# Two-layer modulated trunk: gated linear attention, windowed attentions and MLP

A Trainium2 kernel in Tile, and a series of changes to it. Each change is traced through the code, then its result is given.

The kernel runs two layers over 384 tokens held as eight feature tiles, each layer a mixer of three attention branches followed by an MLP. Work is cut into units: a unit loads a 1024-column weight tile into `raw`, splits it into `whi` and `wlo` for three-term matmuls, and evacuates PSUM accumulators of tag `mm`. Modulation columns, except layer 0's first 16 (from `mod_first`), come from `mod_units`, which accumulate `w_mod` chunks into two `macc` tiles and reduce them through `fold`; `weave` inserts these units among the mixer and MLP units. Attention and gated linear attention run as generators between units. Tile derives all semaphores from the order in which the code is traced, and slots of each tag are handed out in that order too.

## The inputs

The reference program's inputs, by name, type and shape:

~~~text
x_prompt: float32 [1, 128, 1024]
x_sample: float32 [1, 256, 1024]
state_gla: float32 [1, 2, 2, 4, 64, 128]
cache_swa_k: float32 [1, 2, 128, 2, 64]
cache_swa_v: float32 [1, 2, 128, 2, 64]
cache_na_k: float32 [1, 2, 128, 8, 64]
cache_na_v: float32 [1, 2, 128, 8, 64]
c: float32 [1, 1024]
c_ctx: float32 [1024]
w_mod: float32 [2, 1024, 6144]
b_mod: float32 [2, 6144]
norm1: float32 [2, 1024]
norm2: float32 [2, 1024]
w_in: float32 [2, 1024, 6944]
w_a2_f: float32 [2, 16, 256]
b_a_f: float32 [2, 256]
w_a2_b: float32 [2, 16, 256]
b_a_b: float32 [2, 256]
gla_onorm: float32 [2, 128]
qn_swa: float32 [2, 64]
kn_swa: float32 [2, 64]
sink_swa: float32 [2, 8]
qn_na: float32 [2, 64]
kn_na: float32 [2, 64]
rpb_na: float32 [2, 8, 15, 31]
w_pa: float32 [2, 512, 1024]
w_pb: float32 [2, 512, 1024]
w_pc: float32 [2, 512, 1024]
w_o: float32 [2, 1024, 1024]
w_fc1: float32 [2, 1024, 4096]
w_fc2: float32 [2, 4096, 1024]
~~~

## The kernel

This version passes the check below. Parts that the changes do not touch are left out, as marked.

~~~python
from contextlib import ExitStack
import numpy as np
import concourse.bass as bass
import concourse.tile as tile
from concourse import mybir
from concourse._compat import with_exitstack
F32 = mybir.dt.float32
F32R = mybir.dt.float32r
U8 = mybir.dt.uint8
I32 = mybir.dt.int32
AF = mybir.ActivationFunctionType
ALU = mybir.AluOpType
AX = mybir.AxisListType
D = 1024
KT = 8
T = 384
DEPTH = 2
HID = 4096
EPS = 1e-6
BIG = 1.0e30
LEVELS = (64, 32, 16, 8, 4, 2, 1)
OFF = dict(aq=0, ak=256, av=512, ar=1024, al=1536, bq=1568, bk=2080, bv=2208, cq=2336, ck=2848, cv=3360)
GOFF = dict(a=3872, b=4896, c=5920)
CONDS = ((0, slice(0, 128)), (1, slice(128, 384)))
_PAR = [("c", 16)]
# ... lines 26 to 28 left out
PAR = {}
# ... lines 30 to 33 left out
NPAR = _o
@with_exitstack
def trunk_kernel(ctx: ExitStack, tc: tile.TileContext, A: dict):
    nc = tc.nc
    PSUM = bass.MemoryType.PSUM
    pers = ctx.enter_context(tc.tile_pool(name="pers", bufs=1))
    wpool = ctx.enter_context(tc.tile_pool(name="wpool", bufs=3))
    small = ctx.enter_context(tc.tile_pool(name="small", bufs=4))
    npool = ctx.enter_context(tc.tile_pool(name="npool", bufs=1))
    pmm = ctx.enter_context(tc.tile_pool(name="pmm", bufs=4, space=PSUM))
    pbx = ctx.enter_context(tc.tile_pool(name="pbx", bufs=2, space=PSUM))
    dram = ctx.enter_context(tc.tile_pool(name="dram", bufs=1, space=bass.MemoryType.DRAM))
    def act(out, in_, func=AF.Copy, **kw):
        return nc.scalar.activation(out=out, in_=in_, func=func, **kw)
    def behind(later, earlier):
        tc.add_manual_dep(getattr(later, "ins", later), getattr(earlier, "ins", earlier).name,
                          mybir.DependencyInfo(mybir.DependencyClass.NoSync, mybir.DependencyReason.DATA), reason="issue order")
    def tt(out, a, b, op):
        nc.vector.tensor_tensor(out=out, in0=a, in1=b, op=op)
    def stt(out, a, s, b, op0, op1):
        nc.vector.scalar_tensor_tensor(out=out, in0=a, scalar=s, in1=b, op0=op0, op1=op1)
    def ts(out, a, s1, op0, s2=None, op1=None):
        if op1 is None:
            nc.vector.tensor_scalar(out, a, s1, None, op0=op0)
        else:
            nc.vector.tensor_scalar(out, a, s1, s2, op0=op0, op1=op1)
    def mm(out, lhsT, rhs, start=True, stop=True):
        nc.tensor.matmul(out, lhsT, rhs, start=start, stop=stop)
    def bx2(name):
        return pbx.tile([128, 2, 512], F32, tag="bx", name=name)
    def bank(t, b, shape):
        n = int(np.prod(shape[1:]))
        v = t[0:shape[0], b, 0:n]
        return v if len(shape) == 2 else v.rearrange("p (a b) -> p a b", b=shape[2])
    def bx(shape, name):
        return bank(bx2(name), 0, shape)
    def mid(ap, n):
        p, m = ap.shape
        return ap.rearrange("p (o m) -> p o m", o=1).to_broadcast([p, n, m])
    def last(ap, n):
        p, m = ap.shape
        return ap.rearrange("p (m o) -> p m o", o=1).to_broadcast([p, m, n])
    def load(name, shape, dt=F32):
        t = pers.tile(shape, dt, name=name)
        nc.sync.dma_start(out=t, in_=A[name])
        return t
    par = load("par", [128, NPAR])
    ident = load("ident", [128, 128])
    def P(n):
        return par[:, PAR[n]]
    xt = {}
    def alloc_x(ct):
        return pers.tile([128, T], F32, tag=f"x{ct}", name=f"x{ct}")
    xdram = dram.tile([D, T], F32, name="xdram")
    def load_x(ct, src):
        xt[ct] = alloc_x(ct)
        nc.sync.dma_start(out=xt[ct], in_=src[ct * 128:(ct + 1) * 128, :])
    ones = pers.tile([128, 1], F32, name="ones")
    nc.vector.memset(ones, 1.0)
    sT = pers.tile([128, KT, 32], F32, name="sT")
    nc.gpsimd.memset(sT, 0.0)
    fold = pers.tile([128, 32], F32, name="fold")
    nc.vector.tensor_reduce(out=fold, in_=ident.rearrange("p (b i) -> p i b", i=32), axis=AX.X, op=ALU.add)
    th = small.tile([128, 16], F32, tag="s16", name="th")
    act(th, P("c"), AF.Tanh, scale=0.5)
    stt(th, th, 1.0, P("c"), ALU.add, ALU.mult)
    ts(sT[:, :, 0:2], th.rearrange("p (k c) -> p k c", c=2), 0.5, ALU.mult)
    consts = {}
    def late_consts():
        consts["swam"] = load("swam", [128, 2, T])
        for name, shape in (("lvl", [128, len(LEVELS) * 32]), ("colok", [128, 64])):
            r = wpool.tile([128, 1024], F32, tag="raw", name="mraw", bufs=NRAW)[:, :shape[1]]
            nc.sync.dma_start(out=r, in_=A[name])
            consts[name] = pers.tile(shape, U8, name=name)
            nc.vector.tensor_copy(consts[name], r)
        consts["lvl"] = consts["lvl"].rearrange("p (l t) -> p l t", t=32)
        consts["rope"] = load("rope", [128, 2, 2, 64])
        consts["tb"] = []
        for i in range(2):
            t_ = pers.tile([128, 640], F32, name=f"tb{i}")
            nc.gpsimd.memset(t_, 0.0)
            nc.gpsimd.memset(t_[:, 128:512], -BIG)
            consts["tb"].append(t_)
    def rstd(ss, n, inv):
        xe = small.tile([128, 32], F32, tag="rx", name="rx", bufs=2)[:, :n]
        y = small.tile([128, 32], F32, tag="ry", name="ry", bufs=2)[:, :n]
        t = small.tile([128, 32], F32, tag="rt", name="rt", bufs=2)[:, :n]
        ts(xe, ss, inv, ALU.mult, EPS, ALU.add)
        ts(y.bitcast(I32), xe.bitcast(I32), -0.5, ALU.mult, 1597463007.0, ALU.add)
        for _ in range(3):
            tt(t, y, y, ALU.mult)
            stt(t, t, -0.5, xe, ALU.mult, ALU.mult)
            stt(y, t, 1.5, y, ALU.add, ALU.mult)
        return y
    class Unit:
        alloc = None
        pre = None
        def __init__(self, srcs, comp, split=True, needs=()):
            self.srcs, self.comp, self.split, self.needs = srcs, comp, split, needs
        def load(self):
            if self.alloc:
                self.raw = self.alloc()
            else:
                self.raw = wpool.tile([128, 1024], F32, tag="raw", name="raw", bufs=NRAW)
            for dst, src in self.srcs:
                nc.sync.dma_start(out=dst(self.raw), in_=src)
        def cut(self):
            if not self.split:
                return
            self.hi = wpool.tile([128, 1024], F32R, tag="whi", name="whi", bufs=NHI)
            self.lo = wpool.tile([128, 1024], F32R, tag="wlo", name="wlo", bufs=NHI)
            n = self.n
            act(self.hi[:, :n], self.raw[:, :n])
            tt(self.lo[:, :n], self.raw[:, :n], self.hi[:, :n], ALU.subtract)
    units = []
    def add_unit(srcs, comp, n=1024, split=True, needs=()):
        u = Unit(srcs, comp, split, needs)
        u.n = n
        units.append(u)
    modcol = [pers.tile([128, 48, 2], F32, name=f"modcol{l}") for l in range(DEPTH)]
    a1 = [pers.tile([128, KT, 2], F32, name=f"a1_{l}") for l in range(DEPTH)]
    a2 = [pers.tile([128, KT, 2], F32, name=f"a2_{l}") for l in range(DEPTH)]
    g1 = [pers.tile([128, KT, 2], F32, name=f"g1_{l}") for l in range(DEPTH)]
    mdst = {}
    def mod_cols(l, acc, n, pt, dst, bias):
        for i in range(n):
            nc.tensor.transpose(pt[:, i, :], acc[:, i * 128:(i + 1) * 128], ident)
        v = pt.rearrange("p n (j r) -> p n r j", j=4)[:, :, 0:2, :]
        nc.vector.tensor_reduce(out=dst, in_=v, axis=AX.X, op=ALU.add)
        tt(dst, dst, last(bias, 2), ALU.add)
    def mod_done(l, cc):
        if cc in (3, 9):
            d, n = (a1, f"n1{l}") if cc == 3 else (a2, f"n2{l}")
            stt(d[l], modcol[l][:, 4 * cc - 4:4 * cc + 4, :], 1.0, last(P(n), 2), ALU.add, ALU.mult)
        if cc == 5:
            ts(g1[l], modcol[l][:, 16:24, :], 0.5, ALU.mult)
    def mod_units(l, cc, alloc, tmp, raw_alloc=None):
        w = A["w_mod"][l].rearrange("(k p) n -> p k n", p=128)
        out = []
        for u in range(4):
            def comp(un, u=u):
                if u == 0:
                    mdst["acc"] = [alloc(c) for c in range(2)]
                acc = mdst["acc"]
                for i in range(2):
                    kt = 2 * u + i
                    wv = un.raw[:, i * 512:(i + 1) * 512]
                    if kt == 0:
                        ts(acc[0], wv, sT[:, 0, 0:1], ALU.mult)
                        act(acc[1], wv, AF.Copy, scale=sT[:, 0, 1:2])
                    else:
                        stt(acc[0], wv, sT[:, kt, 0:1], acc[0], ALU.mult, ALU.add)
                        act(wv, wv, AF.Copy, scale=sT[:, kt, 1:2])
                        nc.gpsimd.tensor_tensor(out=acc[1], in0=wv, in1=acc[1], op=ALU.add)
                if u == 3:
                    part = small.tile([128, 32], F32, tag="part", name="part", bufs=2)
                    for c in range(2):
                        tr = tmp()
                        nc.vector.transpose(tr, acc[c])
                        nc.vector.tensor_reduce(out=part[:, 16 * c:16 * c + 16], in_=tr.rearrange("p (b j) -> p b j", j=32),
                                                axis=AX.X, op=ALU.add)
                    pv = part.rearrange("p (c q a) -> p a q c", c=2, a=4)
                    ps = bx([128, 4, 2], "md")
                    for a in range(4):
                        mm(ps[32 * a:32 * a + 32], fold, pv[:, a])
                    c4 = slice(4 * cc, 4 * cc + 4)
                    tt(modcol[l][:, c4, :], ps, last(P(f"bm{l}")[:, c4], 2), ALU.add)
                    mod_done(l, cc)
            src = w[:, 2 * u:2 * u + 2, cc * 512:(cc + 1) * 512]
            un = Unit([(lambda r: r.rearrange("p (k n) -> p k n", k=2), src)], comp, split=False)
            un.n = 1024
            un.alloc = raw_alloc
            out.append(un)
        return out
    def mod_first(kt, raws, acc_alloc):
        w = A["w_mod"][0].rearrange("(k p) n -> p k n", p=128)
        class U:
            needs, n, pre = (), 0, None
            def load(self):
                self.raw = []
                for s_ in range(2):
                    r = raws(s_)
                    nc.sync.dma_start(out=r, in_=w[:, :, s_ * D + kt * 128:s_ * D + kt * 128 + 128])
                    self.raw.append(r)
            def cut(self):
                pass
            def comp(self, _):
                ps = mdst["first"][:, 0:2, :]
                for s_ in range(2):
                    for k in range(KT):
                        j = k % 4
                        mm(ps[32 * j:32 * j + 32, s_, :], sT[:, k, :], self.raw[s_][:, k, :], k < 4, k >= 4)
                acc = acc_alloc()[:, 0:256]
                act(acc, ps.rearrange("p s n -> p (s n)"))
                pt = mdst["first"][:, 2:4, :]
                m = modcol[0][:, 0:16, :].rearrange("p (s k) c -> p k s c", s=2)[:, kt]
                mod_cols(0, acc, 2, pt, m, P("bm0")[:, 0:16].rearrange("p (s k) -> p k s", s=2)[:, kt])
                stt(a1[0][:, kt, :], m[:, 1, :], 1.0, P("n10")[:, kt:kt + 1].to_broadcast([128, 2]), ALU.add, ALU.mult)
        return U()
    nst = {}
    def norm_acc(ct):
        sq = npool.tile([128, T], F32, tag="nsq", name="nsq", bufs=2)
        act(sq, xt[ct], AF.Square)
        if ct == 0:
            nst["acc"] = npool.tile([128, T], F32, tag="nacc", name="nacc", bufs=1)
            nc.vector.tensor_copy(nst["acc"], sq)
        elif ct < KT - 1:
            tt(nst["acc"], nst["acc"], sq, ALU.add)
        if ct < KT - 2:
            return
        src = nst["acc"] if ct == KT - 2 else sq
        ps = bx([128, 4], "nss")
        for t in range(3):
            mm(ps[:, t:t + 1], src[:, t * 128:(t + 1) * 128], ones)
        if ct == KT - 2:
            nst["ss"] = small.tile([128, 4], F32, tag="nss", name="nsum", bufs=1)
            ts(nst["ss"][:, 0:3], ps[:, 0:3], 1.0 / D, ALU.mult, EPS, ALU.add)
        else:
            nst["ps"] = ps
    hs = {}
    def norm_head():
        n = small.tile([128, 16], F32, tag="nch", name="nch", bufs=1)
        xe, y, xh, t = n[:, 0:3], n[:, 4:7], n[:, 8:11], n[:, 12:15]
        stt(xe, nst["ps"][:, 0:3], 1.0 / D, nst["ss"][:, 0:3], ALU.mult, ALU.add)
        ts(y.bitcast(I32), xe.bitcast(I32), -0.5, ALU.mult, 1597463007.0, ALU.add)
        ts(xh, xe, -0.5, ALU.mult)
        for _ in range(3):
            for c in range(3):
                c1 = slice(c, c + 1)
                stt(t[:, c1], y[:, c1], xh[:, c1], y[:, c1], ALU.mult, ALU.mult)
            stt(y, t, 1.5, y, ALU.add, ALU.mult)
        pr = bx([128, T], "nrs")
        for c in range(3):
            mm(pr[:, c * 128:(c + 1) * 128], y[:, c:c + 1].to_broadcast([128, 128]), ident)
        rs = npool.tile([128, T], F32, tag="nacc", name="nrb", bufs=1)
        act(rs, pr)
        nst["pr"], nst["rs"] = pr, rs
    def new_h():
        hs["hh"] = pers.tile([128, KT, T + 2], F32R, tag="hh", name="hh")
        hs["hl"] = pers.tile([128, KT, T + 2], F32R, tag="hl", name="hl")
    def scaled(ct, sc, sh):
        if ct == 0:
            new_h()
        hh, hl = hs["hh"], hs["hl"]
        for c, s_ in CONDS:
            act(hh[:, ct, s_], xt[ct][:, s_], AF.Copy, scale=sc[:, ct, c:c + 1])
            stt(hl[:, ct, s_], xt[ct][:, s_], sc[:, ct, c:c + 1], hh[:, ct, s_], ALU.mult, ALU.subtract)
        if ct == KT - 1:
            act(hh[:, :, T:], sh)
            tt(hl[:, :, T:], sh, hh[:, :, T:], ALU.subtract)
    def norm_kt(kt, sc, sh, halloc):
        hh, hl = hs["hh"][:, kt, :T], hs["hl"][:, kt, :T]
        u = npool.tile([128, T], F32, tag="nsq", name="nu", bufs=2)
        tt(u, xt[kt], nst["pr"] if kt == 0 else nst["rs"], ALU.mult)
        h = halloc()
        for c, s_ in CONDS:
            act(hh[:, s_], u[:, s_], AF.Identity, scale=sc[:, kt, c:c + 1], bias=sh[:, kt, c:c + 1])
            ts(h[:, s_], u[:, s_], sc[:, kt, c:c + 1], ALU.mult, sh[:, kt, c:c + 1], ALU.add)
        tt(hl, h, hh, ALU.subtract)
# ... lines 293 to 295 left out
    def spawn(name, gen, front=False):
        if front:
            k = 0
            while k < len(tasks) and tasks[k][0] in fronts:
                k += 1
            tasks.insert(k, (name, gen))
            fronts.add(name)
        else:
            tasks.append((name, gen))
    def step(width=None):
        for name, gen in tasks[:width or WIDTH]:
            try:
                next(gen)
            except StopIteration:
                tasks.remove((name, gen))
                done.add(name)
    def drain(names):
        n = 0
        while not all(x in done for x in names):
            step()
            n += 1
            assert n < 100000
# ... lines 318 to 334 left out
    def feat_units(w, c0, nk, xin, evac, first_needs=(), nc_=2, n=T):
# ... lines 336 to 340 left out
        for u in range(nu):
            def comp(un, u=u):
                hh, hl = xin()
                for c in range(nc_):
                    if u == 0:
                        stt_[c] = pmm.tile([128, n], F32, tag="mm", name="mmf")
                    ps = stt_[c]
                    for i in range(kk):
                        kt = kk * u + i
                        a = i * wid + c * 128
                        wh, wl = un.hi[:, a:a + 128], un.lo[:, a:a + 128]
                        mm(ps, wh, hh(kt), kt == 0, False)
                        mm(ps, wh, hl(kt), False, False)
                        mm(ps, wl, hh(kt), False, kt == nk - 1)
                    if u == nu - 1:
                        evac(c, ps)
# ... lines 357 to 362 left out
    def tok_units(l, pieces, evac):
# ... lines 364 to 367 left out
        for u in range(4):
            def comp(un, u=u):
                for t in range(3):
                    if u == 0:
                        stt_[t] = pmm.tile([128, 512], F32, tag="mm", name="mmt")
                    ps = stt_[t][:, :wid]
                    for i in range(2):
                        kt = 2 * u + i
                        a = hs["hh"][:, kt, t * 128:(t + 1) * 128]
                        b = hs["hl"][:, kt, t * 128:(t + 1) * 128]
                        wh, wl = un.hi[:, i * wid:(i + 1) * wid], un.lo[:, i * wid:(i + 1) * wid]
                        mm(ps, a, wh, kt == 0, False)
                        mm(ps, a, wl, False, False)
                        mm(ps, b, wh, False, kt == KT - 1)
                    if u == 3:
                        evac(t, ps)
# ... lines 384 to 393 left out
    def h_in():
        hh, hl = hs["hh"], hs["hl"]
        return (lambda k: hh[:, k, :T]), (lambda k: hl[:, k, :T])
    def z_in():
        hh, hl = hs["hh"], hs["hl"]
        return (lambda k: hh[:, k, :]), (lambda k: hl[:, k, :])
    def x_update(l, ct, ps, gate):
        for c, s in CONDS:
            stt(xt[ct][:, s], ps[:, s], gate[:, ct, c:c + 1], xt[ct][:, s], ALU.mult, ALU.add)
    def mixer(l, mp):
        M = {}
        us = []
        def mt(shape, tag, bufs, name, dt=F32):
            return mp.tile(shape, dt, tag=tag, name=name, bufs=bufs)
        def t2(name, n=512):
            return mt([128, 512], "t2", 4, name)[:, :n]
        def t3(name):
            return mt([128, 770], "t3", 6, name)
        def w25(name):
            return mt([128, 640], "w25", 4, name)
# ... lines 414 to 427 left out
        def new_oT(m):
            M["oTh" + m] = mt([128, 4, T], "oTh", 2, "oTh", F32R)
            M["oTl" + m] = mt([128, 4, T], "oTl", 2, "oTl", F32R)
# ... lines 431 to 460 left out
        def b_norm():
            ss = small.tile([128, 32], F32, tag="ss", name="ss", bufs=2)
# ... lines 463 to 507 left out
        def c_norm(zs, isk):
            ss = small.tile([128, 32], F32, tag="ss", name="ss", bufs=2)
# ... lines 510 to 533 left out
        def attn_prompt(m):
# ... lines 535 to 542 left out
            mx = small.tile([128, 16], F32, tag="mx", name="mx", bufs=2)
# ... lines 544 to 548 left out
            dn = small.tile([128, 16], F32, tag="dn", name="dn", bufs=2)
# ... lines 550 to 576 left out
        def attn_pair(m, j):
# ... lines 578 to 580 left out
            if m == "C":
                for tb, h in zip(consts["tb"], heads):
# ... lines 583 to 590 left out
                    nc.vector.copy_predicated(out=tb[:, 128:512].rearrange("p (j c) -> p j c", j=6),
                                              mask=mid(consts["colok"], 6),
                                              data=stg.rearrange("p (j c) -> p j c", j=6))
            scs = [t3("sc").rearrange("p (t k) -> p t k", t=2) for _ in range(2)]
            mxs = [small.tile([128, 4], F32, tag="mx2", name="mx2") for _ in range(2)]
            for t in range(2):
# ... lines 597 to 603 left out
                for i, h in enumerate(heads):
                    bias, floor = ((consts["swam"][:, t, :], P(f"sink{l}")[:, h:h + 1]) if m == "B" else
                                   (consts["tb"][i][:, o:o + T], -3.0e38))
                    nc.vector.tensor_tensor_reduce(out=scs[i][:, t, 0:T], in0=ps[:, i, 0:T], in1=bias, scale=1.0, scalar=floor,
                                                   op0=ALU.add, op1=ALU.max, accum_out=mxs[i][:, t:t + 1])
                if t == 1:
                    done.add(N(f"sc{m}{j}"))
                yield
            for h, sc, mx in zip(heads, scs, mxs):
                dn = small.tile([128, 2], F32, tag="dn2", name="dn2")
                n = T
                if m == "B":
                    n = T + 1
                    nc.vector.tensor_copy(sc[:, :, T:T + 1], P(f"sink{l}")[:, h:h + 1].to_broadcast([128, 2]).rearrange("p (t o) -> p t o", o=1))
                ts(mx[:, 2:4], mx[:, 0:2], -1.0, ALU.mult)
                for t in range(2):
                    act(sc[:, t, 0:n], sc[:, t, 0:n], AF.Exp, bias=mx[:, 2 + t:3 + t], accum_out=dn[:, t:t + 1])
                nc.vector.reciprocal(dn, dn)
                for t in range(2):
                    ts(sc[:, t, 0:T], sc[:, t, 0:T], dn[:, t:t + 1], ALU.mult)
                yield
            pv = []
            for half, (r, h, sc) in enumerate(zip(rows, heads, scs)):
                pT = t3("pT")[:, :768].rearrange("p (c q) -> p c q", c=3)
                pp = bx2("pp")
                for t in range(2):
                    for c in range(3):
                        s = c if (m == "B" or t == 0) else (c + 2) % 3
                        nc.tensor.transpose(pp[:, t, s * 128:(s + 1) * 128], sc[:, t, c * 128:(c + 1) * 128], ident)
                act(pT.rearrange("p c (t q) -> p t c q", t=2), pp[:, :, 0:T].rearrange("p t (c q) -> p t c q", c=3))
                pv.append((r, 64 * half if m == "B" else 64 * h, pT))
                yield
            po = bx([128, 256], "po")
            for c in range(3):
                for r, o, pT in pv:
                    mm(po[r, :], M["v" + m][:, 1 + c, o:o + 64], pT[:, c, :], c == 0, c == 2)
            act(M["oTh" + m][:, j, 128:T], po)
            tt(M["oTl" + m][:, j, 128:T], po, M["oTh" + m][:, j, 128:T], ALU.subtract)
            yield
        def gla_pre():
            ps = bx([128, T], "pal")
            alr = t2("alr", T)
            nc.vector.tensor_copy(alr.rearrange("p (t i r) -> p t i r", t=3, i=4),
                                  M["al"].rearrange("p t (o r) -> p t o r", o=1).to_broadcast([128, 3, 4, 32]))
            for t in range(3):
                nc.tensor.transpose(ps[:, t * 128:(t + 1) * 128], alr[:, t * 128:(t + 1) * 128], ident)
            alT = t2("alT", T)
            act(alT, ps)
            wa2 = t2("wa2", 128)
            for i in range(4):
                nc.sync.dma_start(out=wa2[32 * i:32 * i + 32], in_=A["wa2"][l][:, 128 * i:128 * i + 128])
            yield
            FP = mt([128, 2, 2, T], "qTB", 1, "FP")
            pz = [bx2("pz") for _ in range(2)]
            for c0, n in ((0, 256), (256, 128)):
                for i in range(4):
                    r = slice(32 * i, 32 * i + 32)
                    mm(pz[i // 2][:, i % 2, c0:c0 + n], wa2[r, :], alT[r, c0:c0 + n])
            e = []
            for d in range(2):
                e.append(t3("e")[:, :768].rearrange("p (a t) -> p a t", a=2))
                for p in range(2):
                    b = P(f"ba{l}")[:, 2 * d + p:2 * d + p + 1]
                    act(e[d][:, p, :], pz[d][:, p, 0:T], AF.Abs, bias=b)
                    ts(FP[:, d, p, :], pz[d][:, p, 0:T], b, ALU.add, 0.0, ALU.min)
                yield
            ex = [act(e[d], e[d], AF.Exp, scale=-1.0) for d in range(2)]
            ln = [act(e[d], e[d], AF.Ln, bias=1.0) for d in range(2)]
            behind(ln[0], ex[1])
            yield
            tot = mt([128, 2], "tot", 1, "tot")
            for d in range(2):
                tt(e[d], FP[:, d], e[d], ALU.subtract)
                for p in range(2):
                    L = e[d][:, p, :]
                    F = FP[:, d, p, :]
# ... lines 680 to 689 left out
        def gla_main():
            qa, ka = M["aqk"][:, 0:2, :], M["aqk"][:, 2:4, :]
            FP = M["FP"]
            S0 = mt([128, 2, 4, 128], "vC", 1, "S0")
            nc.vector.memset(S0, 0.0)
            for d in range(2):
                for hp in range(2):
                    nc.sync.dma_start(
                        out=S0[64 * hp:64 * hp + 64, d].rearrange("d (g h) v -> h d g v", h=2)[hp],
                        in_=A["state_gla"][0, l, d].rearrange("(g h) d v -> h d g v", h=2)[hp])
            As5 = mt([128, 5, 2, 2, 128], "kTC", 1, "As")
            As = [As5[:, i] for i in range(3)]
            def products(Q, K, t, put, c0=0, s=None):
                s = t if s is None else s
                pa = bx2("pA")
                ps = [bank(pa, hp, [128, 2, 128]) for hp in range(2)]
                for g in range(2):
                    for hp in range(2):
                        r = slice(64 * hp, 64 * hp + 64)
                        mm(ps[hp][:, g, :], K[r, g, s * 128 - c0:s * 128 - c0 + 128], Q[r, g, t * 128 - c0:t * 128 - c0 + 128])
                for hp in range(2):
                    put(hp, ps[hp])
# ... lines 712 to 722 left out
            def place(src, w, x, put):
                for hp in range(2):
                    for k in range(128 // w):
                        r, c = slice(w * k, w * k + w), w * (k ^ x)
                        put(As5[r, 0:3, hp, :, c:c + w], src[hp][r].rearrange("p (t g) w -> p t g w", g=2))
# ... lines 728 to 730 left out
            def decay(b):
                E = []
# ... lines 733 to 742 left out
            E = decay(LEVELS[0])
            yield
            for li, b in enumerate(LEVELS):
                Q, K = t3("Q")[:, :768], t3("K")[:, :768]
# ... lines 747 to 754 left out
                if li + 1 < len(LEVELS):
                    E = decay(LEVELS[li + 1])
# ... lines 757 to 765 left out
            E = []
# ... lines 767 to 774 left out
            Q, K = (t3("Q")[:, :512].rearrange("p (a t) -> p a t", a=2) for _ in range(2))
# ... lines 776 to 787 left out
            QS = []
            for d in range(2):
# ... lines 790 to 792 left out
                else:
                    tb_ = small.tile([128, 2], F32, tag="tots", name="tots")
# ... lines 795 to 800 left out
            KS = t3("ks")[:, :512].rearrange("p (d a t) -> p d a t", d=2, a=2)
            fb = small.tile([128, 2], F32, tag="tots", name="fb")
# ... lines 803 to 828 left out
            for t in range(3):
# ... lines 830 to 841 left out
                ss = small.tile([128, 32], F32, tag="ss", name="ss", bufs=2)
# ... lines 843 to 856 left out
        def after(names, gen):
            while not all(n in done for n in names):
                yield
            yield from gen
        N = lambda s: f"{s}.{l}"
# ... lines 862 to 874 left out
        def ev_cq(t, ps):
            if t == 0:
                drain([N(f"bn{i}") for i in range(3)])
            cqk[t] = w25("cq")[:, :512]
            act(cqk[t], ps)
            if t == 2:
                spawn(N("cq"), c_norm(dict(cqk), False), front=FRONT)
        def ev_ck(t, ps):
            if t == 0:
                drain([N(f"cq{i}") for i in range(3)])
            cqk[t] = w25("ck")[:, :512]
            nc.vector.tensor_copy(cqk[t], ps)
            if t == 2:
                spawn(N("ck"), c_norm(dict(cqk), True), front=FRONT)
# ... lines 889 to 899 left out
        def ev_ar(t, ps):
            s = t2("srt")
            act(s, ps, AF.Tanh, scale=0.5)
            M["sr"][t] = w25("sr")[:, :512]
            stt(M["sr"][t], s, 1.0, ps, ALU.add, ALU.mult)
        def ev_aqk(i, ps):
            if i == 0:
                M["aqk"] = mt([128, 4, T], "aqk", 1, "aqk")
            act(M["aqk"][:, i, :], ps, AF.Copy, scale=0.125 if i < 2 else 1.0)
        if l == 0:
            fps = {}
            for kt in range(KT):
                def comp(un, kt=kt):
                    if kt == 0:
                        for c in range(4):
                            fps[c] = pmm.tile([128, T], F32, tag="mm", name="mmf")
                        two = bx2("mmt")
                        for t in range(3):
                            fps[4 + t] = two[:, t, :] if t < 2 else mdst["pair"][:, 0, :]
                    hh, hl = hs["hh"][:, kt, :T], hs["hl"][:, kt, :T]
                    for c in range(4):
                        wh, wl = un.hi[:, c * 128:(c + 1) * 128], un.lo[:, c * 128:(c + 1) * 128]
                        mm(fps[c], wh, hh, kt == 0, False)
                        mm(fps[c], wl, hh, False, False)
                        mm(fps[c], wh, hl, False, kt == KT - 1)
                        if kt == KT - 1:
                            ev_aqk(c, fps[c])
                    for t in range(3):
                        c = slice(t * 128, (t + 1) * 128)
                        ps = fps[4 + t]
                        wh, wl = un.hi[:, 512:1024], un.lo[:, 512:1024]
                        mm(ps, hh[:, c], wh, kt == 0, False)
                        mm(ps, hh[:, c], wl, False, False)
                        mm(ps, hl[:, c], wh, False, kt == KT - 1)
                        if kt == KT - 1:
                            qk[t] = w25("qk")
                            (act if t != 1 else nc.vector.tensor_copy)(qk[t][:, 0:512], ps)
# ... lines 937 to 942 left out
        else:
            def ev_aqk_z(i, ps):
                if i == 0:
                    M["aqk"] = mt([128, 4, T], "aqk", 1, "aqk")
                o = M["aqk"][:, i, :]
                sw = small.tile([128, 2], F32, tag="sw", name="sw")
                nc.vector.tensor_copy(sw, ps[:, T:])
                tt(o, ps[:, :T], nst["rs"], ALU.mult)
                for c, s_ in CONDS:
                    ts(o[:, s_], o[:, s_], sw[:, c:c + 1], ALU.add, 0.125 if i < 2 else 1.0, ALU.mult)
            def ev_bq(t, ps):
                qk[t] = w25("qk")
                (act if t != 1 else nc.vector.tensor_copy)(qk[t][:, 0:512], ps)
            us += feat_units(A["w_in"][l], OFF["aq"], KT, z_in, ev_aqk_z, nc_=4, n=T + 2)
            bu = tok_units(l, [(OFF["bq"], 512)], ev_bq)
            for u, un in enumerate(bu):
                def pre(u=u):
                    for kt in (2 * u, 2 * u + 1):
                        norm_kt(kt, a1[l], modcol[l][:, 0:8, :], lambda: t3("nh")[:, :T])
# ... lines 962 to 967 left out
        def ev_av(t, ps):
            act(M["vA"][:, t, :], ps)
        us += tok_units(l, [(OFF["av"], 512)], ev_av)
        def ev_ar2(t, ps):
            ev_ar(t, ps)
            if t == 2:
                spawn(N("gmain"), after([N("gpre"), N("aCp")] + [N(f"aC{j}") for j in range(4)], gla_main()))
# ... lines 975 to 979 left out
        def o_in(m):
            def f():
                hh, hl = M["oTh" + m.upper()], M["oTl" + m.upper()]
                return (lambda k: hh[:, k, :]), (lambda k: hl[:, k, :])
            return f
        def ev_gate(cp):
            def f(c, ps):
                thr[2 * cp + c] = mt([128, T], "thr", 2, "thr")
                act(thr[2 * cp + c], ps, AF.Tanh, scale=0.5)
            return f
# ... lines 990 to 1017 left out
        def m_in():
            def g(i):
                return lambda k: mh["lo" if k < 4 else "hi"][i][:, k % 4, :]
            return g(0), g(1)
        def ev_o(cp):
            def f(c, ps):
                ct = 2 * cp + c
                x_update(l, ct, ps, g1[l])
                norm_acc(ct)
                scaled(ct, a2[l], modcol[l][:, 24:32, :])
            return f
# ... lines 1029 to 1031 left out
    def mlp(l, fp):
        h2 = {}
        us = []
        def ev1(hp):
            def f(c, ps):
                if not h2:
                    h2["h"] = fp.tile([128, 32, T], F32R, tag="h2h", name="h2h", bufs=1)
                    h2["l"] = fp.tile([128, 32, T], F32R, tag="h2l", name="h2l", bufs=1)
                i = 2 * hp + c
                r = fp.tile([128, T], F32, tag="rl", name="rl", bufs=2)
                sw = small.tile([128, 2], F32, tag="sw", name="sw")
# ... lines 1043 to 1050 left out
        def h2_in():
            return (lambda k: h2["h"][:, k, :]), (lambda k: h2["l"][:, k, :])
        def ev2(cp):
            def f(c, ps):
                ct = 2 * cp + c
                x_update(l, ct, ps, modcol[l][:, 40:48, :])
                if l == DEPTH - 1:
                    (nc.gpsimd if ct < KT - 2 else nc.scalar).dma_start(out=A["o_y"][ct * 128:(ct + 1) * 128, :], in_=xt[ct])
                else:
                    nc.gpsimd.dma_start(out=xdram[ct * 128:(ct + 1) * 128, :], in_=xt[ct])
                    norm_acc(ct)
                    scaled(ct, a1[l + 1], modcol[l + 1][:, 0:8, :])
            return f
# ... lines 1064 to 1070 left out
    def weave(us, extra, start, every):
        out = []
        extra = list(extra)
        n = 0
        for i, u in enumerate(us):
            out.append(u)
            while extra and i >= start + n * every:
                out.append(extra.pop(0))
                n += 1
        return out + extra
    import contextlib
    sched = tc.manual_schedule() if MANUAL else contextlib.nullcontext()
    with sched:
        for l in range(DEPTH):
            with tc.tile_pool(name=f"mix{l}", bufs=1) as mp:
                def mods(l_, ccs):
                    def acc(c):
                        return npool.tile([128, 512], F32, tag="nsq", name="macc", bufs=2)
                    def tmp():
                        return mp.tile([128, 512], F32, tag="t2", name="mtr", bufs=4)
                    return [u for cc in ccs for u in mod_units(l_, cc, acc, tmp)]
                us = mixer(l, mp)
                if l == 0:
                    n = [0]
                    def raws(s_):
                        tag, b_, w_ = (("oTh", 2, 1536), ("oTl", 2, 1536), ("kTC", 1, 2560), ("vC", 1, 2048))[(0, 1, 0, 1, 2, 3)[n[0] % 6]]
                        n[0] += 1
                        return mp.tile([128, w_], F32, tag=tag, name="mraw", bufs=b_)[:, :1024].rearrange("p (k n) -> p k n", k=KT)
                    def acc():
                        return mp.tile([128, 512], F32, tag="t2", name="macc", bufs=4)
                    first = us[:KT]
                    us = us[KT:]
                    mod = [mod_first(kt, raws, acc) for kt in range(KT)]
                    for ct in range(KT):
                        load_x(ct, A["x"])
                    mod[0].load()
                    mod[0].load = lambda: None
                    for ct in range(KT):
                        norm_acc(ct)
                    mix = mod[:MF]
                    for kt in range(KT):
                        mix += mod[kt + MF:kt + MF + 1] + [first[kt]]
                    pre0 = first[0].pre
                    def start():
                        norm_head()
                        new_h()
                        pre0()
                        late_consts()
                    first[0].pre = start
                    mdst["pair"] = bx2("md")
                    mdst["first"] = bank(mdst["pair"], 1, [128, 4, 128])
                    run(mix, 0)
                    us = weave(us, mods(0, range(4, MA)), MOD0, MODE0)
                else:
                    norm_head()
                    us = weave(us, mods(1, range(MB, MC)), MOD1, MODE1)
                run(us, RATE)
            with tc.tile_pool(name=f"mlp{l}", bufs=1) as fp:
                us = mlp(l, fp)
                ex = []
                for l_, cc in [(0, i) for i in range(MA, 12)] + [(1, i) for i in (2, 3, 0, 1, 4, 5, 6, 7, 8, 9, 10, 11)[:MB]] if l == 0 else [(1, i) for i in range(MC, 12)]:
                    ex += mod_units(l_, cc, lambda i: fp.tile([128, 512], F32, tag=f"macc{i}", name="macc", bufs=1),
                                    lambda: npool.tile([128, 512], F32, tag="nsq", name="mtr", bufs=2),
                                    lambda: fp.tile([128, 1024], F32, tag="mraw", name="mraw", bufs=2))
                us = weave(us, ex, MODS, MODM)
                run(us, 0)
MANUAL = False
RATE, WIDTH, FRONT = 1.3, 3, False
MF = 1
MA, MB, MC = 10, 6, 10
MOD0, MODE0, MOD1, MODE1, MODS, MODM = 5, 1.7, 12, 2.2, 2, 2
LA = 6, 3
NRAW = 3
NHI = 3
def _consts():
    f = np.float32
    i = np.arange(128)
    swam = np.zeros((128, 2, 384), f)
    swam[:, 0, 128:256] = np.where(i[None, :] <= i[:, None], 0, -BIG)
    swam[:, 1, 0:128] = np.where(i[None, :] >= i[:, None], 0, -BIG)
    lvl = np.zeros((128, len(LEVELS), 32), f)
    j = i[:32]
    for k, b in enumerate(LEVELS):
        lvl[:, k, :] = (i[:, None] % 32 // (2 * b) == j[None, :] // (2 * b)) & (i[:, None] // b % 2 != j[None, :] // b % 2)
    cq = i % 64
    cs = np.clip(cq - 8, 0, 48)
    ck = np.arange(64)
    colok = ((ck[None, :] >= cs[:, None]) & (ck[None, :] < cs[:, None] + 16)).astype(f)
    n = np.arange(256)
    inv = (f(10000.0) ** (-np.arange(16, dtype=f) / f(16))).astype(f)
    ar = (n // 64).astype(f)[:, None] * inv[None, :]
    ac = (n % 64).astype(f)[:, None] * inv[None, :]
    cos = np.concatenate([np.cos(ar), np.cos(ar), np.cos(ac), np.cos(ac)], 1)
    sin = np.concatenate([-np.sin(ar), np.sin(ar), -np.sin(ac), np.sin(ac)], 1)
    rope = np.stack([cos, sin]).reshape(2, 2, 128, 64).transpose(2, 0, 1, 3).astype(f)
    return dict(ident=np.eye(128, dtype=f), swam=swam, lvl=lvl.reshape(128, -1), colok=colok, rope=rope)
def _layout(inputs):
    f = np.float32
    g = {k: np.asarray(v) for k, v in inputs.items()}
    out = _consts()
    out["x"] = np.concatenate([g["x_prompt"][0], g["x_sample"][0]], 0).T
    par = np.zeros((128, NPAR), f)
    def col(v):
        return v.reshape(-1, 128).T
    par[:, PAR["c"]] = np.stack([col(g["c_ctx"]), col(g["c"][0])], -1).reshape(128, 16)
    wa2 = np.zeros((DEPTH, 32, 512), f)
    for l in range(DEPTH):
        par[:, PAR[f"n1{l}"]] = col(g["norm1"][l])
        par[:, PAR[f"n2{l}"]] = col(g["norm2"][l])
        par[:, PAR[f"ba{l}"]] = np.concatenate([col(g["b_a_f"][l]), col(g["b_a_b"][l])], 1)
        par[:, PAR[f"bm{l}"]] = col(g["b_mod"][l])
        par[:, PAR[f"on{l}"]] = g["gla_onorm"][l][:, None]
        par[:, PAR[f"qc{l}"]] = np.tile(g["qn_na"][l], 2)[:, None]
        par[:, PAR[f"kc{l}"]] = np.tile(g["kn_na"][l], 2)[:, None]
        par[:, PAR[f"sink{l}"]] = g["sink_swa"][l][None, :]
        par[:, PAR[f"qs{l}"]] = g["qn_swa"][l][None, :]
        par[:, PAR[f"ks{l}"]] = g["kn_swa"][l][None, :]
        par[:, PAR[f"kr{l}"]] = g["kn_na"][l][None, :]
        wa2[l, 0:16, 0:256] = g["w_a2_f"][l]
        wa2[l, 16:32, 256:512] = g["w_a2_b"][l]
    out["par"] = par
    out["wa2"] = wa2
    out["rpb"] = np.broadcast_to(g["rpb_na"].reshape(DEPTH, 1, 3720), (DEPTH, 64, 3720))
    for k in ("state_gla", "cache_swa_k", "cache_swa_v", "cache_na_k", "cache_na_v", "w_mod", "w_in",
              "w_pa", "w_pb", "w_pc", "w_o", "w_fc1", "w_fc2"):
        out[k] = g[k]
    return {k: np.ascontiguousarray(v) for k, v in out.items()}
_OUTS = dict(o_y=(D, T), o_state=(DEPTH, 2, 4, 64, 128), o_swa_k=(DEPTH, 128, 128), o_swa_v=(DEPTH, 128, 128),
             o_na_k=(DEPTH, 128, 512), o_na_v=(DEPTH, 128, 512))
def _results(r):
    y = r["o_y"].T
    return (np.ascontiguousarray(y[None, :128]), np.ascontiguousarray(y[None, 128:]),
            r["o_state"][None],
            r["o_swa_k"].reshape(1, DEPTH, 128, 2, 64), r["o_swa_v"].reshape(1, DEPTH, 128, 2, 64),
            r["o_na_k"].reshape(1, DEPTH, 128, 8, 64), r["o_na_v"].reshape(1, DEPTH, 128, 8, 64))
def kernel(**inputs):
    import concourse.bacc as _bacc
# ... lines 1208 to 1212 left out
    for k, a in _layout(inputs).items():
        arrays[f"in_{k}_dram"] = a
        aps[k] = nc.dram_tensor(f"in_{k}_dram", a.shape, _mybir.dt.from_np(a.dtype), kind="ExternalInput").ap()
    for k, s in _OUTS.items():
        aps[k] = nc.dram_tensor(f"out_{k}_dram", s, F32, kind="ExternalOutput").ap()
# ... lines 1218 to 1222 left out
~~~

## The check

Each version is built for the chip and then run in the instruction-level simulator with its race detector on. The run must end, and the outputs must be finite and agree with the reference within bounds. A version can fail by a data race (a PSUM bank conflict among them), a semaphore race, a deadlock, NaN or inf, wrong values, a read of memory that it has not written, or a refusal by the build. The simulator fills memory that was never written with NaN and refuses most reads of bytes that still belong to an earlier tile. Tile gives a tile its slot at its first write; tiles of one tag take their slots in the order in which the code first writes them, while other ready work may be reordered; a deadlock over slots is found when the kernel is built.

## Change 1, to the kernel above

~~~diff
--- before.py
+++ after.py
@@ -92,8 +92,7 @@
     nc.vector.memset(ones, 1.0)
     sT = pers.tile([128, KT, 32], F32, name="sT")
     nc.gpsimd.memset(sT, 0.0)
-    fold = pers.tile([128, 32], F32, name="fold")
-    nc.vector.tensor_reduce(out=fold, in_=ident.rearrange("p (b i) -> p i b", i=32), axis=AX.X, op=ALU.add)
+    fold = load("fold", [128, 32])
     th = small.tile([128, 16], F32, tag="s16", name="th")
     act(th, P("c"), AF.Tanh, scale=0.5)
     stt(th, th, 1.0, P("c"), ALU.add, ALU.mult)
@@ -650,8 +649,7 @@
             alT = t2("alT", T)
             act(alT, ps)
             wa2 = t2("wa2", 128)
-            for i in range(4):
-                nc.sync.dma_start(out=wa2[32 * i:32 * i + 32], in_=A["wa2"][l][:, 128 * i:128 * i + 128])
+            nc.sync.dma_start(out=wa2, in_=A["wa2"][l])
             yield
             FP = mt([128, 2, 2, T], "qTB", 1, "FP")
             pz = [bx2("pz") for _ in range(2)]
@@ -1138,13 +1136,14 @@
 RATE, WIDTH, FRONT = 1.3, 3, False
 MF = 1
 MA, MB, MC = 10, 6, 10
-MOD0, MODE0, MOD1, MODE1, MODS, MODM = 5, 1.7, 12, 2.2, 2, 2
+MOD0, MODE0, MOD1, MODE1, MODS, MODM = 5, 1.7, 6, 2.4, 2, 2
 LA = 6, 3
 NRAW = 3
 NHI = 3
 def _consts():
     f = np.float32
     i = np.arange(128)
+    fold = (i[:, None] % 32 == i[None, :32]).astype(f)
     swam = np.zeros((128, 2, 384), f)
     swam[:, 0, 128:256] = np.where(i[None, :] <= i[:, None], 0, -BIG)
     swam[:, 1, 0:128] = np.where(i[None, :] >= i[:, None], 0, -BIG)
@@ -1163,7 +1162,7 @@
     cos = np.concatenate([np.cos(ar), np.cos(ar), np.cos(ac), np.cos(ac)], 1)
     sin = np.concatenate([-np.sin(ar), np.sin(ar), -np.sin(ac), np.sin(ac)], 1)
     rope = np.stack([cos, sin]).reshape(2, 2, 128, 64).transpose(2, 0, 1, 3).astype(f)
-    return dict(ident=np.eye(128, dtype=f), swam=swam, lvl=lvl.reshape(128, -1), colok=colok, rope=rope)
+    return dict(ident=np.eye(128, dtype=f), fold=fold, swam=swam, lvl=lvl.reshape(128, -1), colok=colok, rope=rope)
 def _layout(inputs):
     f = np.float32
     g = {k: np.asarray(v) for k, v in inputs.items()}
@@ -1173,7 +1172,7 @@
     def col(v):
         return v.reshape(-1, 128).T
     par[:, PAR["c"]] = np.stack([col(g["c_ctx"]), col(g["c"][0])], -1).reshape(128, 16)
-    wa2 = np.zeros((DEPTH, 32, 512), f)
+    wa2 = np.zeros((DEPTH, 4, 32, 128), f)
     for l in range(DEPTH):
         par[:, PAR[f"n1{l}"]] = col(g["norm1"][l])
         par[:, PAR[f"n2{l}"]] = col(g["norm2"][l])
@@ -1186,10 +1185,11 @@
         par[:, PAR[f"qs{l}"]] = g["qn_swa"][l][None, :]
         par[:, PAR[f"ks{l}"]] = g["kn_swa"][l][None, :]
         par[:, PAR[f"kr{l}"]] = g["kn_na"][l][None, :]
-        wa2[l, 0:16, 0:256] = g["w_a2_f"][l]
-        wa2[l, 16:32, 256:512] = g["w_a2_b"][l]
+        for p in range(2):
+            wa2[l, p, 0:16] = g["w_a2_f"][l][:, p * 128:(p + 1) * 128]
+            wa2[l, 2 + p, 16:32] = g["w_a2_b"][l][:, p * 128:(p + 1) * 128]
     out["par"] = par
-    out["wa2"] = wa2
+    out["wa2"] = wa2.reshape(DEPTH, 128, 128)
     out["rpb"] = np.broadcast_to(g["rpb_na"].reshape(DEPTH, 1, 3720), (DEPTH, 64, 3720))
     for k in ("state_gla", "cache_swa_k", "cache_swa_v", "cache_na_k", "cache_na_v", "w_mod", "w_in",
               "w_pa", "w_pb", "w_pc", "w_o", "w_fc1", "w_fc2"):
~~~

The change loads `fold` from a host constant, fetches `wa2` in one DMA from a host array rearranged into four row blocks, and sets `MOD1, MODE1` to 6, 2.4. Two things are to be checked: whether each 32-row block of `wa2` holds the columns its matmul in `gla_pre` expects, and whether layer 1's `macc` tiles and `norm_kt`'s `nu` tiles can share the two `nsq` slots in the new unit order.

`_layout` fills `wa2[l, p, 0:16]` from `w_a2_f` and `wa2[l, 2 + p, 16:32]` from `w_a2_b`, 128 columns each. The reshape puts block i at rows 32i to 32i + 31, the rows that `wa2[r, :]` reads for matmul i, and they are the former columns 128i to 128i + 127. That place holds.

In layer 1, `us[0]` to `us[3]` are the `aq` units and `us[4]` to `us[7]` the `bq` units, whose `pre` runs two `norm_kt` each. With 6 + 2.4n, `weave` puts the first chunk's four units after `us[6]`, `us[9]`, `us[11]` and `us[14]`. The first takes both `nsq` slots as `macc`; only the fourth frees them.

`us[7]` then needs `nu` for kt 6. Without it `hl` is missing, so `us[7]` keeps its `whi` and `bq` keeps three of four `mm` slots. `us[8]` needs at least two accumulators and stalls, so it and `us[9]` keep the other two `whi`. `us[10]`, `us[11]` and `us[12]` cannot be cut and hold all three `raw` slots. `us[13]` cannot load, nor can the fourth unit behind it. The circle is closed.

Verdict: it deadlocks.

Result: the version deadlocked.

~~~text
DeadlockException: Deadlock detected!
Tile nu_7896 (needed by I-7897, InstTensorTensor from kernel.py::52) is waiting for a slot of tag 'nsq' of pool 'npool' (bufs=2); all of that tag's slots are held by macc_7887, macc_7888.
Tile S0_9583 (needed by I-9584, InstMemset from kernel.py::692) is waiting for a slot of tag 'vC' of pool 'mix1' (bufs=1); all of that tag's slots are held by vC_7556.
Tile mmt_7949 (needed by I-7950, InstMatmult from kernel.py::61) is waiting for a slot of tag 'mm' of pool 'pmm' (bufs=4); all of that tag's slots are held by mmt_7778, mmt_7785, mmt_7792, mmt_7942.
Tile whi_7938 (needed by I-7940, InstActivation from kernel.py::47) is waiting for a slot of tag 'whi' (without tag= or offset=, a tile's tag is its name) of pool 'wpool' (bufs=3); all of that tag's slots are held by whi_7801, whi_7842, whi_7883.
[cut]
~~~

## Change 2, to the kernel above

~~~diff
--- before.py
+++ after.py
@@ -650,8 +650,7 @@
             alT = t2("alT", T)
             act(alT, ps)
             wa2 = t2("wa2", 128)
-            for i in range(4):
-                nc.sync.dma_start(out=wa2[32 * i:32 * i + 32], in_=A["wa2"][l][:, 128 * i:128 * i + 128])
+            nc.sync.dma_start(out=wa2, in_=A["wa2"][l])
             yield
             FP = mt([128, 2, 2, T], "qTB", 1, "FP")
             pz = [bx2("pz") for _ in range(2)]
@@ -1145,6 +1144,7 @@
 def _consts():
     f = np.float32
     i = np.arange(128)
+    fold = (i[:, None] % 32 == i[None, :32]).astype(f)
     swam = np.zeros((128, 2, 384), f)
     swam[:, 0, 128:256] = np.where(i[None, :] <= i[:, None], 0, -BIG)
     swam[:, 1, 0:128] = np.where(i[None, :] >= i[:, None], 0, -BIG)
@@ -1163,7 +1163,7 @@
     cos = np.concatenate([np.cos(ar), np.cos(ar), np.cos(ac), np.cos(ac)], 1)
     sin = np.concatenate([-np.sin(ar), np.sin(ar), -np.sin(ac), np.sin(ac)], 1)
     rope = np.stack([cos, sin]).reshape(2, 2, 128, 64).transpose(2, 0, 1, 3).astype(f)
-    return dict(ident=np.eye(128, dtype=f), swam=swam, lvl=lvl.reshape(128, -1), colok=colok, rope=rope)
+    return dict(ident=np.eye(128, dtype=f), fold=fold, swam=swam, lvl=lvl.reshape(128, -1), colok=colok, rope=rope)
 def _layout(inputs):
     f = np.float32
     g = {k: np.asarray(v) for k, v in inputs.items()}
@@ -1173,7 +1173,7 @@
     def col(v):
         return v.reshape(-1, 128).T
     par[:, PAR["c"]] = np.stack([col(g["c_ctx"]), col(g["c"][0])], -1).reshape(128, 16)
-    wa2 = np.zeros((DEPTH, 32, 512), f)
+    wa2 = np.zeros((DEPTH, 4, 32, 128), f)
     for l in range(DEPTH):
         par[:, PAR[f"n1{l}"]] = col(g["norm1"][l])
         par[:, PAR[f"n2{l}"]] = col(g["norm2"][l])
@@ -1186,10 +1186,11 @@
         par[:, PAR[f"qs{l}"]] = g["qn_swa"][l][None, :]
         par[:, PAR[f"ks{l}"]] = g["kn_swa"][l][None, :]
         par[:, PAR[f"kr{l}"]] = g["kn_na"][l][None, :]
-        wa2[l, 0:16, 0:256] = g["w_a2_f"][l]
-        wa2[l, 16:32, 256:512] = g["w_a2_b"][l]
+        for p in range(2):
+            wa2[l, p, 0:16] = g["w_a2_f"][l][:, p * 128:(p + 1) * 128]
+            wa2[l, 2 + p, 16:32] = g["w_a2_b"][l][:, p * 128:(p + 1) * 128]
     out["par"] = par
-    out["wa2"] = wa2
+    out["wa2"] = wa2.reshape(DEPTH, 128, 128)
     out["rpb"] = np.broadcast_to(g["rpb_na"].reshape(DEPTH, 1, 3720), (DEPTH, 64, 3720))
     for k in ("state_gla", "cache_swa_k", "cache_swa_v", "cache_na_k", "cache_na_v", "w_mod", "w_in",
               "w_pa", "w_pb", "w_pc", "w_o", "w_fc1", "w_fc2"):
~~~

The change rearranges `wa2` on the host into four stacked 32-row blocks, loads it with one DMA in `gla_pre`, and adds a host array `fold` to the inputs while the kernel still computes its own. Two things are to be checked: whether rows `32 * i` to `32 * i + 32` of the new `wa2` equal the former column block `i`, and whether the input `fold`, which no instruction reads, is harmless.

The former array held `w_a2_f` in rows 0 to 15 of columns 0 to 255 and `w_a2_b` in rows 16 to 31 of columns 256 to 511. The new one sets `wa2[l, p, 0:16]` and `wa2[l, 2 + p, 16:32]` from 128-column slices, so entry (i, r, c) equals the former (r, 128i + c), zeros included. `wa2.reshape(DEPTH, 128, 128)` makes that row 32i + r. Source and destination are both 128 by 128, so partition 32i + r receives what DMA i used to put there, and matmul i reads it through `r = slice(32 * i, 32 * i + 32)`. Tile makes the matmuls wait for the DMA. The tile keeps its place among the `t2` tiles.

`_layout` starts from `_consts()`, so `kernel` declares one more external input, `in_fold_dram`, of 128 × 32 × 4 = 16384 bytes in HBM. The SBUF tile `fold` is still written by `nc.vector.tensor_reduce` from `ident`, and `mm(ps[32 * a:32 * a + 32], fold, pv[:, a])` reads that tile. The extra input takes no slot and changes no value.

Verdict: it passes the check.

Result: the version passed the check.

## Change 3, to the kernel above

~~~diff
--- before.py
+++ after.py
@@ -167,43 +167,52 @@
             stt(d[l], modcol[l][:, 4 * cc - 4:4 * cc + 4, :], 1.0, last(P(n), 2), ALU.add, ALU.mult)
         if cc == 5:
             ts(g1[l], modcol[l][:, 16:24, :], 0.5, ALU.mult)
+    class Later:
+        needs, pre = (), None
+        def __init__(self, comp):
+            self.comp = lambda un: comp()
+        def load(self):
+            pass
+        def cut(self):
+            pass
     def mod_units(l, cc, alloc, tmp, raw_alloc=None):
         w = A["w_mod"][l].rearrange("(k p) n -> p k n", p=128)
-        out = []
+        c4 = slice(4 * cc, 4 * cc + 4)
+        out, st = [], {}
         for u in range(4):
             def comp(un, u=u):
                 if u == 0:
-                    mdst["acc"] = [alloc(c) for c in range(2)]
-                acc = mdst["acc"]
+                    st["acc"] = [alloc(c) for c in range(2)]
                 for i in range(2):
                     kt = 2 * u + i
                     wv = un.raw[:, i * 512:(i + 1) * 512]
-                    if kt == 0:
-                        ts(acc[0], wv, sT[:, 0, 0:1], ALU.mult)
-                        act(acc[1], wv, AF.Copy, scale=sT[:, 0, 1:2])
-                    else:
-                        stt(acc[0], wv, sT[:, kt, 0:1], acc[0], ALU.mult, ALU.add)
-                        act(wv, wv, AF.Copy, scale=sT[:, kt, 1:2])
-                        nc.gpsimd.tensor_tensor(out=acc[1], in0=wv, in1=acc[1], op=ALU.add)
-                if u == 3:
-                    part = small.tile([128, 32], F32, tag="part", name="part", bufs=2)
                     for c in range(2):
-                        tr = tmp()
-                        nc.vector.transpose(tr, acc[c])
-                        nc.vector.tensor_reduce(out=part[:, 16 * c:16 * c + 16], in_=tr.rearrange("p (b j) -> p b j", j=32),
-                                                axis=AX.X, op=ALU.add)
-                    pv = part.rearrange("p (c q a) -> p a q c", c=2, a=4)
-                    ps = bx([128, 4, 2], "md")
-                    for a in range(4):
-                        mm(ps[32 * a:32 * a + 32], fold, pv[:, a])
-                    c4 = slice(4 * cc, 4 * cc + 4)
-                    tt(modcol[l][:, c4, :], ps, last(P(f"bm{l}")[:, c4], 2), ALU.add)
-                    mod_done(l, cc)
+                        acc, s_ = st["acc"][c], sT[:, kt, c:c + 1]
+                        if kt == 0:
+                            ts(acc, wv, s_, ALU.mult)
+                        else:
+                            stt(acc, wv, s_, acc, ALU.mult, ALU.add)
             src = w[:, 2 * u:2 * u + 2, cc * 512:(cc + 1) * 512]
             un = Unit([(lambda r: r.rearrange("p (k n) -> p k n", k=2), src)], comp, split=False)
             un.n = 1024
             un.alloc = raw_alloc
             out.append(un)
+        def total(c):
+            if c == 0:
+                st["part"] = small.tile([128, 32], F32, tag="part", name="part", bufs=2)
+            part = st["part"]
+            tr = tmp()
+            nc.vector.transpose(tr, st["acc"][c])
+            nc.vector.tensor_reduce(out=part[:, 16 * c:16 * c + 16], in_=tr.rearrange("p (b j) -> p b j", j=32), axis=AX.X, op=ALU.add)
+            if c == 1:
+                pv = part.rearrange("p (c q a) -> p a q c", c=2, a=4)
+                ps = bx([128, 4, 2], "md")
+                for a in range(4):
+                    mm(ps[32 * a:32 * a + 32], fold, pv[:, a])
+                tt(modcol[l][:, c4, :], ps, last(P(f"bm{l}")[:, c4], 2), ALU.add)
+                mod_done(l, cc)
+        for c in range(2):
+            out.append(Later(lambda c=c: total(c)))
         return out
     def mod_first(kt, raws, acc_alloc):
         w = A["w_mod"][0].rearrange("(k p) n -> p k n", p=128)
@@ -1137,8 +1146,8 @@
 MANUAL = False
 RATE, WIDTH, FRONT = 1.3, 3, False
 MF = 1
-MA, MB, MC = 10, 6, 10
-MOD0, MODE0, MOD1, MODE1, MODS, MODM = 5, 1.7, 12, 2.2, 2, 2
+MA, MB, MC = 10, 8, 10
+MOD0, MODE0, MOD1, MODE1, MODS, MODM = 5, 1.5, 30, 2, 2, 2
 LA = 6, 3
 NRAW = 3
 NHI = 3
~~~

The change puts both `mod_units` accumulations on the vector engine, moves each chunk's reduction into two `Later` units, and retunes `MB`, `MODE0`, `MOD1` and `MODE1`. Two things are to be checked: whether `weave` places the units that write `a1[1]` before `ev2` of layer 0 calls `scaled`, and whether each mixer's `total` calls write `a2[l]` and release the `nsq` accumulators before `ev_o` needs them.

`a1[1]` is written by `mod_done` at the end of chunk (1, 3), the fourth of `ex` after (0, 10), (0, 11) and (1, 2). A chunk now has six units, so that write is in unit n = 23, which `weave` puts after `us[48]` (2 + 2n). The MLP has 64 units: 32 for the 16 column pairs of the first product, then four pairs of eight for the second product. The first `ev2` therefore runs in `us[39]`, where `scaled` uses `scale=sc[:, ct, c:c + 1]` with `sc` being `a1[1]`. The read is traced before any write, so nothing makes it wait, and it meets unwritten memory.

A second fault is met later: chunk (1, 1) finishes behind `us[63]`, where ct 7 reads `modcol[1][:, 0:8, :]` as `sh`.

Mixer 0 carries 36 extra units at 5 + 1.5n, the last after `us[58]`; mixer 1 carries 12, the last after `us[52]`. By the printed offsets and the three projections that read through `o_in`, at least 60 units precede `w_o`. Both `a2[l]` and the freed `nsq` pair are thus ready for `ev_o`, but layer 0's MLP already breaks.

Verdict: it reads memory that it has not written, or goes out of bounds.

Result: the version read memory that it had not written, or went out of bounds.

~~~text
RuntimeError: Attempt to read data for sbuf tensor a1_1_93 (id: 15) accessed memory that's uninitialized
~~~

## Change 4, to the kernel above

~~~diff
--- before.py
+++ after.py
@@ -650,8 +650,7 @@
             alT = t2("alT", T)
             act(alT, ps)
             wa2 = t2("wa2", 128)
-            for i in range(4):
-                nc.sync.dma_start(out=wa2[32 * i:32 * i + 32], in_=A["wa2"][l][:, 128 * i:128 * i + 128])
+            nc.sync.dma_start(out=wa2, in_=A["wa2"][l])
             yield
             FP = mt([128, 2, 2, T], "qTB", 1, "FP")
             pz = [bx2("pz") for _ in range(2)]
~~~

The change replaces the four DMAs that fill `wa2` in `gla_pre` with one DMA from `A["wa2"][l]`, leaving `_layout` as it was. Two things are to be checked: whether the shape of `A["wa2"][l]` matches the 128 by 128 destination, and whether partitions `32 * i` to `32 * i + 32` of `wa2` receive column block `i`, as the `pz` matmuls require.

`_layout` still builds `np.zeros((DEPTH, 32, 512), f)`, so `A["wa2"][l]` has 32 rows of 512, while the destination `t2("wa2", 128)` has 128 partitions of 128. Both patterns name 16384 elements, so the counts agree although the shapes do not. Paired in pattern order, each source row of 512 fills four consecutive partitions: partition p receives row p // 4, columns 128 (p % 4) onward.

The matmul for i reads `wa2[r, :]` and `alT[r, c0:c0 + n]` with `r = slice(32 * i, 32 * i + 32)`, and row 32i + r of `alT` holds low-rank component r. It therefore needs row r of column block i in that partition. It finds row 8i + r // 4 of block r % 4. Partition 1 holds row 0 of block 1 instead of row 1 of block 0, and partitions 2 and 3 hold zeros, since blocks 2 and 3 begin at row 16.

`pz` is wrong for every gate, and `FP` and `e` carry it into the decays, the state and the mixer output. Layer 0's result then feeds layer 1, so its keys and values are wrong as well.

Verdict: it gives wrong values.

Result: the version gave wrong values.

~~~text
output 0 (1, 128, 1024): relative error 3.285e-01 (under 2e-2 is asked for); farthest at (0, 14, 726): -7.927883148193359 for 0.9786431789398193
output 1 (1, 256, 1024): relative error 4.160e-01 (under 2e-2 is asked for); farthest at (0, 159, 873): 6.0468974113464355 for -6.010644435882568
output 2 (1, 2, 2, 4, 64, 128): relative error 4.628e-01 (under 2e-2 is asked for); farthest at (0, 1, 1, 3, 17, 67): 58.6456413269043 for 188.0108642578125
output 3 (1, 2, 128, 2, 64): relative error 1.357e-01 (under 2e-2 is asked for); farthest at (0, 1, 126, 1, 58): 1.1413962841033936 for -0.0487077422440052
output 4 (1, 2, 128, 2, 64): relative error 1.314e-01 (under 2e-2 is asked for); farthest at (0, 1, 55, 1, 34): 1.9102064371109009 for 3.58610200881958
[cut]
~~~
